# A change to a kernel

A Trainium2 kernel in raw Bass. Each change is traced through the code before it is run; then its result is given, and at the end why.

## The inputs

From the reference program:

~~~python
D_MODEL = 2048
BATCH = 1
SEQ = 256
DEPTH = 1
EPS = 1e-6
BLOCK = 128
NEG_INF = -1e30
MLA_HEADS = 8
MLA_NOPE = 128
MLA_ROPE = 64
MLA_V = 128
MLA_Q_RANK = 512
MLA_KV_RANK = 256
MLA_QK = MLA_NOPE + MLA_ROPE
ROPE_THETA = 10000.0
SWA_HEADS = 16
SWA_KV_HEADS = 2
SWA_HD = 64
SWA_GROUP = SWA_HEADS // SWA_KV_HEADS
WINDOW = 128
N_BUCKETS = 32
MAX_DISTANCE = 128
PEER_HEADS = 8
PEER_NKEYS = 128
PEER_N = PEER_NKEYS * PEER_NKEYS
PEER_DQ = 256
PEER_TOPK = 16
PEER_CHUNK = 64
MLA_OUT = MLA_HEADS * MLA_V
SWA_OUT = SWA_HEADS * SWA_HD
MIX_WIDTH = MLA_OUT + SWA_OUT
IN_SPLITS = (MLA_Q_RANK, MLA_KV_RANK, MLA_ROPE, SWA_HEADS * SWA_HD, SWA_KV_HEADS * SWA_HD, SWA_KV_HEADS * SWA_HD)
IN_COLS = sum(IN_SPLITS)
GRID_W = 64
DA_HEADS = 4
DA_HEAD_DIM = 128
DA_WIDTH = DA_HEADS * 2 * DA_HEAD_DIM
Q_BLOCK = 128
NA_HEADS = 8
NA_HEAD_DIM = 128
NA_WIDTH = NA_HEADS * NA_HEAD_DIM
NA_KH_MAX = 8
NA_KW = 16
D_FF = 4 * D_MODEL
N_BRANCHES = 2
IN_COLS_2 = sum(IN_SPLITS_2)
def setup_inputs(seed=0):
    out = dict(first_inputs(seed))
    for name, value in second_inputs(seed + 1).items():
        if name != "x":
            out[name + "_2"] = value
    return out
def setup_inputs(seed=0):
    import zlib
    import numpy as np
    out = dict(_drawn_inputs(seed))
    spreads = {}
    factors = {'swa_sinks': 2.759, 'lam_k1_2': 64.0, 'na_rpb_2': 4.796, 'lam_k2_2': 3.724}
    for name, (base, spread) in spreads.items():
        noise = np.random.default_rng([zlib.crc32(name.encode()), seed]).standard_normal(out[name].shape)
        drawn = base * np.exp(spread * noise) if base else spread * noise
        out[name] = __import__('jax').numpy.asarray(drawn.astype(out[name].dtype))
    for name, factor in factors.items():
        out[name] = (out[name] * factor).astype(out[name].dtype)
    return out
~~~

## The kernel

This version passes the check below. Parts that the changes do not touch are left out, as marked.

~~~python
import numpy as np
NPIECE = 1024
def threshold_rows():
    import math
    thr = [float(b) for b in range(17)]
    for j in range(1, 16):
        thr.append(float(math.ceil(16.0 * 8.0 ** (j / 16.0) - 1e-9)))
    thr[0] = -3.0e38
    return np.array(thr + [3.0e38], np.float32)
def constants():
    p = np.arange(128)
    c = np.zeros((128, 882), np.float32)
# ... lines 13 to 19 stand in the diff
    qc = p % 64
    start = np.clip(qc - 8, 0, 48)
    kc = np.arange(64)
    c[:, 514:578] = np.where((kc[None] >= start[:, None]) & (kc[None] < start[:, None] + 16), 0.0, -1e30)
    inv = (1.0 / (np.float32(10000.0) ** (np.arange(0, 128, 2, dtype=np.float32) / np.float32(128)))).astype(np.float32)
    ang = np.arange(256, dtype=np.float32)[:, None] * inv[None]
    c[:, 578:706] = np.cos(ang).astype(np.float32).reshape(2, 128, 64).transpose(1, 0, 2).reshape(128, 128)
# ... lines 27 to 30 left out
def build(nc, D, out):
# ... lines 32 to 36 left out
    i32, u32 = mybir.dt.int32, mybir.dt.uint32
# ... lines 38 to 40 left out
    with ExitStack() as ctx:
# ... lines 42 to 44 left out
        def sem(name):
            if name not in sems:
                sems[name] = ctx.enter_context(nc.semaphore(name))
            return sems[name]
# ... lines 49 to 53 left out
        BH = sb("BH", [128, 16, 256], f32r)
        BL = sb("BL", [128, 16, 256], f32r)
        R = sb("R", [128, 2, 2048])
        Y = sb("Y", [128, 2, 2048])
        M = sb("M", [128, 12288])
        PTb = sb("PTb", [128, 2, 512])
        TMP = sb("TMP", [128, 1024])
        C = sb("C", [128, 882])
        GC = sb("GC", [128, 92])
        GR = sb("GR", [128, 400])
        POS = sb("POS", [128, 322], i32)
# ... lines 65 to 71 stand in the diff
        iota16 = C[:, 866:882]
        Yf = Y[:, :, :].rearrange("p t n -> p (t n)")
        Rf = R[:, :, :].rearrange("p t n -> p (t n)")
        def bf(ap):
            return ap.bitcast(f32)
        def row2(a, n, src):
            return src[:, a:a + n].rearrange("p (t n) -> p t n", t=2)
        def hl(buf, k0=0):
# ... lines 80 to 99 left out
        V16 = M[:, 4096:4608].rearrange("p (t h k) -> p t h k", t=2, h=16)
        I16 = M[:, 4608:5120].rearrange("p (t h k) -> p t h k", t=2, h=16)
        I16u = I16.bitcast(u32)
        cand = M[:, 5120:7168].rearrange("p (h a b) -> p h a b", h=8, a=16)
        cmp_ = M[:, 7168:9216].rearrange("p (h k r) -> p h k r", h=8, k=16)
        W2 = M[:, 9216:9344].rearrange("p (h k) -> p h k", h=8)
        P2 = M[:, 9344:9472].rearrange("p (h k) -> p h k", h=8)
# ... lines 107 to 119 stand in the diff
        QA = M[:, 0:2048].rearrange("p (k n) -> p k n", k=8)
        KA = M[:, 2048:4096].rearrange("p (k n) -> p k n", k=8)
        VA = M[:, 4096:6144].rearrange("p (t n) -> p t n", t=2)
        VN = M[:, 6144:8192].rearrange("p (t n) -> p t n", t=2)
        QN = Yf[:, 0:2048].rearrange("p (k n) -> p k n", k=8)
        KN = Yf[:, 2048:4096].rearrange("p (k n) -> p k n", k=8)
# ... lines 126 to 162 left out
        s_vec = sem("vector_step")
        def walk(steps):
            count, latest, passed = {}, {}, {}
            def go(step, *a):
                if step in steps:
                    steps[step](*a)
            def up(engine, name):
                count[name] = count.get(name, 0) + 1
                latest[engine] = (sem(name), count[name])
                return latest[engine]
            def landing(name):
                count[name] = count.get(name, 0) + 16
                return (sem(name), count[name])
# ... lines 176 to 183 left out
            def fresh(engine, *toks):
                need = {}
                for s, v in flat(toks):
                    if v > max(passed.get((engine, s.name), 0), need.get(s.name, (s, 0))[1]):
                        need[s.name] = (s, v)
                for name, (s, v) in need.items():
                    passed[engine, name] = v
                return list(need.values())
# ... lines 192 to 202 left out
                def give(self, item, *toks):
                    self.free.append((item, list(toks)))
            tasks, idle = [], []
# ... lines 206 to 216 left out
            def wait_for(slots):
                while not slots.free:
                    yield
                return slots.free.pop(0)
# ... lines 221 to 238 left out
            misc = Slots([4, 5, 6, 7])
# ... lines 240 to 301 left out
            def transposed(srcs, bank, *toks):
                go("transpose", srcs, bank, fresh("PE", toks))
                return up("PE", "transposed")
            def trans_split(src, kts, hi, lo, gcol, toks, free, done, pause=True):
                for k0 in range(0, kts, 2):
                    bank, bfree = yield from wait_for(misc)
                    tk = transposed([src(k0 + i, t) for i in range(2) for t in range(2)], bank, toks, bfree)
# ... lines 309 to 311 left out
                    wa = fresh("ACT", tk, free)
                    th = up("ACT", "x_hi")
# ... lines 314 to 323 left out
            def sum_squares(src, junk, F, toks):
                ss, r = stat(2), stat(2)
                wa, ta = fresh("ACT", toks), up("ACT", "row_square")
                go("row_squares", src(0), src(1), junk(0), junk(1), ss, F, r, wa, fresh("DVE", toks), fresh("DVE", ta))
                return r, up("DVE", "root")
            def norm_T(src, F, g0, hi, lo, dst, toks, free, ssp=None, done=None, delay=0):
# ... lines 330 to 335 left out
                def later():
# ... lines 337 to 340 left out
                    def scaled(c):
                        if c < F:
                            wa, ta = fresh("ACT", tr, free), up("ACT", "row_scaled_a")
# ... lines 344 to 375 left out
            def evac2(pair, b, last, dst, *toks):
                wa, ta = fresh("ACT", last, toks), up("ACT", "out_a")
# ... lines 378 to 382 left out
            def attend(scores, U, nk, scale, sink, pslots, blocks, pv, finish, combine=None, per_head=None):
                bank, bfree = yield from wait_for(misc)
                tk = scores(bank, bfree)
                yield
                m, nm, sm, ri = stat(U), stat(U), stat(U), stat(U)
# ... lines 388 to 405 left out
                bank, bfree = yield from wait_for(misc)
                tk = transposed([ps[:, 128 * n:128 * n + 128] for n in range(blocks)], bank, te, bfree)
# ... lines 408 to 419 left out
                bank, bfree = yield from wait_for(misc)
                tk = pv(bank, PTb[:, pt, :], [tc, bfree])
# ... lines 422 to 426 left out
            t_gr, t_bd = landing("gain_rows_landed"), landing("table_landed")
# ... lines 428 to 431 left out
            for j in range(4):
                go("x_square", j, ssx, fresh("ACT", t_x[j]), fresh("DVE", t_x[j]))
# ... lines 434 to 439 stand in the diff
                td, t2, tk = {}, {}, {}
                def sub(n):
                    pair, qb, kb, c = chunks[n]
                    go("distance", n % 2, qb, kb, c, fresh("POOL", t_pos, t2[n - 2] if n >= 2 else x_read))
                    td[n] = up("POOL", "distance")
# ... lines 445 to 450 left out
                for n in range(13):
# ... lines 452 to 459 left out
                    bank, bfree = yield from wait_for(misc)
# ... lines 461 to 472 left out
            rows = Slots([row2(2048 + 1024 * i, 1024, Rf) for i in range(2)], x_read)
# ... lines 474 to 484 left out
            def k_side(te=te):
                ts, free = yield from wait_for(rows)
# ... lines 487 to 495 left out
                for k in range(2):
                    bank, bfree = yield from wait_for(misc)
                    tk = transposed([pad[:, t, k, d] for d in range(2) for t in range(2)], bank, tn, bfree)
# ... lines 499 to 508 left out
            def kpe_side(bank=bank, last=last):
# ... lines 510 to 514 left out
                bank, bfree = yield from wait_for(misc)
                go("kpe_turn", half, bank, fresh("PE", tc, bfree))
                tk = up("PE", "kpe_turned")
# ... lines 518 to 526 left out
            def q_side(ts, te, j):
# ... lines 528 to 530 left out
                for k0 in (0, 2):
                    bank, bfree = yield from wait_for(misc)
                    tk = transposed([ts[:, t, 128 * (k0 + i):128 * (k0 + i) + 128] for i in range(2) for t in range(2)],
# ... lines 534 to 547 left out
            def swa_unit(t, h0):
                U = 2 if t else 4
# ... lines 550 to 680 left out
            def mla_unit(t, h0):
                U = 2 if t else 4
# ... lines 683 to 704 left out
            everything = everyone()
# ... lines 706 to 723 left out
            everything = everyone()
            nA = norm_T(lambda t: R[:, t, :], 2048, 38, hl(AH), hl(AL), lambda t: Y[:, t, :], everything,
                        everything, ssp=ssr)
            nB = []
            for j in range(4):
                pair, b, last = gemm_t("peer_w_q", 8 * j, 16, AH, AL, nA)
                wa, ta = fresh("ACT", last, everything), up("ACT", "q_hi")
# ... lines 731 to 735 left out
            def sub_scores():
                for c in range(2):
                    i, split = piece("sub_keys", c)
                    for q4 in range(2):
                        for t in range(2):
                            bank, bfree = take(misc)
                            end = q4 == 1 and t == 1
                            go("sub_scores", i, c, q4, t, bank, end, split, fresh("PE", nB, bfree))
                            split = []
                            tk = used_up() if end else up("PE", "sub_scores")
                            go("sub_out", c, q4, t, bank, fresh("ACT", tk, norm_read))
                            te = up("ACT", "sub_out")
# ... lines 748 to 753 stand in the diff
                        go("top16", SC[:, t, hp, :], V16[:, t, hp, :], I16u[:, t, hp, :], fresh("DVE", t_sc, everything))
                        last = up("DVE", "top16")
# ... lines 756 to 762 stand in the diff
                            yield
                        go("candidates", t, h, fresh("DVE", last))
                        last = up("DVE", "candidates")
                    yield
                    for h in range(8):
                        go("top16", cand[:, h].rearrange("p a b -> p (a b)"), W2[:, h, :], P2u[:, h, :], fresh("DVE", last))
# ... lines 769 to 779 stand in the diff
                    a = up("DVE", "rank_halves")
                    for q in range(2):
                        for h in (0, 4):
                            hs = slice(h, h + 4)
                            go("rank_match", q, hs, fresh("DVE", a))
                            a = up("DVE", "rank_match")
                            yield
# ... lines 787 to 834 stand in the diff
                fetch(1)
                for _ in range(4):
                    yield
                yield from prepare(0)
            gel_slots = Slots([0, 1], everything)
            a_written = {}
            def u_post(pair, b, last, j):
                gi, gfree = take(gel_slots)
                go("gelu", gi, b, fresh("ACT", last, gfree))
                tg = up("ACT", "gelu")
# ... lines 845 to 849 left out
            def fetch(sc):
# ... lines 851 to 853 left out
            def prepare(sc):
                free = vdone.get(sc - 2)
                done = wB[sc] = []
                for k0 in range(0, 8, 2):
                    go("expert_gate", sc, k0, fresh("DVE", lt[sc]))
                    t1 = up("DVE", "expert_gate")
                    wa, th = fresh("ACT", t1, free, bar), up("ACT", "expert_hi")
# ... lines 861 to 866 left out
            for j in range(32):
                pair, b, last = gemm_t("peer_u", 8 * j, 16, AH, AL, nA)
                u_post(pair, b, last, j)
                if j == 0:
                    finish_tasks()
                    sub_scores()
                    q_read = latest["PE"]
# ... lines 874 to 890 left out
            everything = everyone()
            nA = norm_T(lambda t: R[:, t, :], 2048, 54, hl(AH), hl(AL), lambda t: Y[:, t, :], everything,
                        everything, ssp=ssr)
            rows = Slots([M[:, 8192 + 1024 * i:9216 + 1024 * i].rearrange("p (t n) -> p t n", t=2) for i in range(2)],
# ... lines 895 to 906 left out
            def qk_post(pair, b, last, name, dst, j):
                ts, free = take(rows)
                te = evac2(pair, b, last, lambda t: ts[:, t, :], free)
                def later():
                    yield
                    tt = []
# ... lines 913 to 916 left out
                    for k0 in (0, 2):
                        bank, bfree = yield from wait_for(misc)
                        tk = transposed([ts[:, t, 128 * (k0 + i):128 * (k0 + i) + 128] for i in range(2) for t in range(2)],
# ... lines 920 to 946 left out
            def na_unit(h):
                def scores(bank, bfree):
                    go("na_mask", h % 2, fresh("DVE", nb_t[h]))
                    tb = up("DVE", "na_masked")
                    go("na_scores", bank, h, fresh("PE", tdone["QN"], tdone["KN"], bfree, tb))
                    tk = up("PE", "scores")
# ... lines 953 to 965 left out
            def branch_a():
                yield from pipelined([da_unit(h, t) for h in range(4) for t in range(2)], 2)
                tt = []
# ... lines 969 to 1016 left out
            def mixed(j, tok):
                yield
                for i in range(2):
                    wa, th = fresh("ACT", tok, t_gate[7]), up("ACT", "mix_hi")
# ... lines 1021 to 1080 left out
            everything = everyone()
            go("load_post", "post_mlp", fresh("POOL", everything))
            t_gw = landing("post_landed")
            nA = norm_T(lambda t: R[:, t, :], 2048, 70, hl(AH), hl(AL), lambda t: Y[:, t, :], [t_R, everything],
                        everything, ssp=ssr)
            y_free = None
            rows = Slots([M[:, 4096 + 512 * i:4608 + 512 * i] for i in range(4)], everything)
# ... lines 1088 to 1138 left out
        def tensor_program(e):
            def mm(outp, l, r, start, stop):
                return e.matmul(outp, l, r, start=start, stop=stop)
# ... lines 1142 to 1225 left out
            def mla_scores(bank, t, h0, U, nk, ready):
# ... lines 1227 to 1240 left out
            def mla_pv(bank, pt, h0, U, nk, ready):
# ... lines 1242 to 1250 left out
            def sub_scores(i, c, q4, t, bank, end, split, ready):
# ... lines 1252 to 1256 left out
                for m in range(4):
# ... lines 1258 to 1260 left out
                    o = banks[bank][:, 128 * m:128 * m + 128]
                    mm(o, BH[:, hp, a], whi[:, s, w], True, False)
# ... lines 1263 to 1277 stand in the diff
                for c in range(2):
                    last = mm(banks[bank][:, 256 * c:256 * c + 256], QA[:, 2 * h + c, 128 * t:128 * t + 128],
# ... lines 1280 to 1296 left out
            def na_pv(bank, pt, h, ready):
                for mark in ready:
                    e.wait_ge(*mark)
                for t in range(2):
                    for kb in range(2):
                        last = mm(banks[bank][:, 128 * t:128 * t + 128],
                                  pt[:, 256 * t + 128 * kb:256 * t + 128 * kb + 128],
                                  VN[:, kb, 128 * h:128 * h + 128], kb == 0, kb == 1)
# ... lines 1305 to 1311 stand in the diff
                e.activation(o, x, func, **kw).then_inc(sem(name), 1)
            def consts(wpe, wact, wdve):
                for mark in wact:
                    e.wait_ge(*mark)
            def split(n):
# ... lines 1317 to 1319 left out
                e.activation(whi[:, n % NH, :], raw[:, n % NR, :], ACT.Copy).then_inc(s_hi, 1)
# ... lines 1321 to 1406 left out
            def sub_out(c, q4, t, bank, ready):
# ... lines 1408 to 1410 left out
                act(SC[:, t, h0:h0 + 4, :], banks[bank][:, :].rearrange("p (h n) -> p h n", h=4), ACT.Copy, "sub_out")
            def gate_exp(ready):
# ... lines 1413 to 1432 stand in the diff
                for m in range(2):
                    last = e.activation(gels[gi][:, 2 * m:2 * m + 2, :], b[m][:, :].rearrange("p (k n) -> p k n", k=2),
                                        ACT.Gelu_apprx_tanh)
                last.then_inc(sem("gelu"), 1)
            def expert_split(sc, k0, ready, _):
# ... lines 1438 to 1480 left out
            def up_hi(ts, k, ready):
                for mark in ready:
                    e.wait_ge(*mark)
                act(BH[:, k:k + 2, :], ts.rearrange("p (k n) -> p k n", k=2), ACT.Copy, "up_hi")
            walk({"consts": consts, "split": split, "x_square": x_square, "x_split": x_split, "row_squares": row_squares,
                  "row_scale": row_scale, "head_square": head_square, "evac2": evac2, "row_exp": row_exp,
# ... lines 1487 to 1493 stand in the diff
        def vector_program(e):
            at, turn = [0], [0]
            def then(instruction):
                at[0] += 1
                instruction.then_inc(s_vec, 1)
            def root(ss, n, F, y, mul=1.0):
# ... lines 1500 to 1503 left out
                e.wait_ge(s_vec, at[0])
                then(e.tensor_single_scalar(a.bitcast(i32), x.bitcast(i32), 1, ALU.logical_shift_right))
                e.wait_ge(s_vec, at[0])
                then(e.tensor_scalar(y.bitcast(i32), a.bitcast(i32), -1.0, 1597463007.0, ALU.mult, ALU.add))
                for i in range(3):
                    e.wait_ge(s_vec, at[0])
                    then(e.tensor_tensor(a, y, y, ALU.mult))
                    e.wait_ge(s_vec, at[0])
                    then(e.scalar_tensor_tensor(out=b, in0=a, scalar=-0.5, in1=x, op0=ALU.mult, op1=ALU.mult))
                    e.wait_ge(s_vec, at[0])
# ... lines 1514 to 1516 left out
                if mul != 1.0:
                    then(last)
                    e.wait_ge(s_vec, at[0])
# ... lines 1520 to 1524 left out
            def split(n):
                e.wait_ge(s_hi, n + 1)
                e.tensor_tensor(wlo[:, n % NH, :], raw[:, n % NR, :], bf(whi[:, n % NH, :]), ALU.subtract).then_inc(s_lo, 1)
            def x_square(j, ssx, _, landed):
# ... lines 1529 to 1531 left out
                e.tensor_tensor_reduce(out=Y[:, 1, c], in0=R[:, 1, c], in1=R[:, 1, c], scale=1.0, scalar=0.0, op0=ALU.mult,
                                       op1=ALU.add, accum_out=ssx[:, 1, j:j + 1]).then_inc(sem("x_square_v"), 1)
            def norm_stat(ssp, ss, F, r, ready):
# ... lines 1535 to 1537 left out
                e.wait_ge(s_vec, at[0])
                root(ss, 2, F, r).then_inc(sem("root"), 1)
            def row_squares(s0, s1, j0, j1, ss, F, r, _, ready, other):
# ... lines 1541 to 1544 left out
                e.wait_ge(s_vec, at[0])
# ... lines 1546 to 1553 left out
            def x_split(bank, hi, lo, g, _, ready):
# ... lines 1555 to 1557 left out
                if g is None:
                    e.tensor_tensor(lo, b, bf(hi), ALU.subtract).then_inc(sem("x_lo"), 1)
# ... lines 1560 to 1564 left out
            def head_scale(tmp, x, U, L, mul, ss, r, ready):
# ... lines 1566 to 1568 left out
                e.wait_ge(s_vec, at[0])
                then(root(ss, 2 * U, L, r, mul))
                e.wait_ge(s_vec, at[0])
# ... lines 1572 to 1682 left out
            def mla_out(bank, t, h0, U, ri, ready):
                for mark in ready:
                    e.wait_ge(*mark)
                e.tensor_tensor(heads(OM[:, t, :], 8)[:, h0:h0 + U, :], heads(banks[bank][:, 0:128 * U], U),
                                ri.unsqueeze(2).to_broadcast([128, U, 128]), ALU.mult).then_inc(sem("mla_out"), 1)
# ... lines 1688 to 1696 left out
            def q_scale(ssq, rq, ready):
# ... lines 1698 to 1700 left out
                e.wait_ge(s_vec, at[0])
                root(ssq[:, 0].rearrange("p t h -> p (t h)"), 16, 192, rq.rearrange("p t h -> p (t h)"),
                     192 ** -0.5).then_inc(sem("q_scale"), 1)
            def k_scale(ssk, sspe, rk, ready):
# ... lines 1705 to 1707 left out
                e.wait_ge(s_vec, at[0])
                root(ssk.rearrange("p t h -> p (t h)"), 16, 192, rk.rearrange("p t h -> p (t h)")).then_inc(sem("k_scale"), 1)
            def k_rows(x, r, ready):
                for mark in ready:
                    e.wait_ge(*mark)
                e.tensor_tensor(x, x, r.unsqueeze(2).to_broadcast([128, 4, 128]), ALU.mult).then_inc(sem("k_rows"), 1)
# ... lines 1714 to 1736 left out
            def top16(vals, outv, outi, ready):
# ... lines 1738 to 1740 left out
                e.wait_ge(s_vec, at[0])
                then(e.max_index(outi[:, 0:8], outv[:, 0:8], vals))
                e.wait_ge(s_vec, at[0])
                then(e.match_replace(vals, outv[:, 0:8], vals, -3.0e38))
                e.wait_ge(s_vec, at[0])
                then(e.max(outv[:, 8:16], vals))
                e.wait_ge(s_vec, at[0])
# ... lines 1748 to 1752 left out
            def candidates(t, h, ready):
# ... lines 1754 to 1756 left out
                e.tensor_tensor(cand[:, h], v4[:, h, 0, :].unsqueeze(2).to_broadcast([128, 16, 16]),
                                v4[:, h, 1, :].unsqueeze(1).to_broadcast([128, 16, 16]),
                                ALU.add).then_inc(sem("candidates"), 1)
            def gate_gap(ready):
                for mark in ready:
# ... lines 1762 to 1768 stand in the diff
                then(e.tensor_reduce(sm, w3, AX.X, ALU.add))
# ... lines 1770 to 1776 stand in the diff
                pu = [x.bitcast(u32) for x in pij]
                flatp = P2u.rearrange("p h k -> p (h k)")
                e.tensor_single_scalar(pu[0], flatp, 4, ALU.logical_shift_right)
                then(e.tensor_single_scalar(pu[1], flatp, 15, ALU.bitwise_and))
                e.wait_ge(s_vec, at[0])
                e.tensor_copy(pij[0], pu[0])
                e.tensor_copy(pij[1], pu[1]).then_inc(sem("rank_halves"), 1)
            def rank_match(q, hs, ready):
# ... lines 1785 to 1788 left out
                e.tensor_tensor(cmp_[:, hs], p_, io, ALU.is_equal).then_inc(sem("rank_match"), 1)
            def rank_pick(t, q, hs, ready):
# ... lines 1791 to 1793 left out
                e.tensor_tensor(cmp_[:, hs], cmp_[:, hs], i4[:, hs, q, :].unsqueeze(2).to_broadcast([128, 4, 16, 16]),
                                ALU.mult).then_inc(sem("rank_pick"), 1)
            def rank_sum(q, hs, ready):
                for mark in ready:
# ... lines 1798 to 1823 stand in the diff
            def expert_split(sc, k0, _, ready):
                for mark in ready:
                    e.wait_ge(*mark)
                o = 8 * (sc % 2) + k0
                e.tensor_tensor(BL[:, o:o + 2, :], glt[sc % 2][:, 256 * k0:256 * k0 + 512].rearrange("p (k n) -> p k n", k=2),
                                bf(BH[:, o:o + 2, :]), ALU.subtract).then_inc(sem("expert_lo"), 1)
# ... lines 1830 to 1838 left out
            def lam_(lam, le, ready):
# ... lines 1840 to 1842 left out
                e.wait_ge(s_vec, at[0])
                e.tensor_scalar(lam, lam, LAM0, None, ALU.add).then_inc(sem("lam"), 1)
            def da_combine(ps, ri, rl, lam, ready):
# ... lines 1846 to 1848 left out
                e.wait_ge(s_vec, at[0])
                then(e.tensor_scalar(ps[:, 256:512], ps[:, 256:512], rl, None, ALU.mult))
                e.wait_ge(s_vec, at[0])
                e.scalar_tensor_tensor(out=ps[:, 0:256], in0=ps[:, 0:256], scalar=ri[:, 0:1], in1=ps[:, 256:512],
                                       op0=ALU.mult, op1=ALU.subtract).then_inc(sem("da_combined"), 1)
            def na_mask(i, ready):
# ... lines 1855 to 1857 left out
                e.tensor_tensor(v, v, namask.unsqueeze(1).to_broadcast([128, 8, 64]), ALU.add).then_inc(sem("na_masked"), 1)
            def na_out(bank, h, ri, ready):
                for mark in ready:
                    e.wait_ge(*mark)
                e.tensor_tensor(QN[:, h, :].rearrange("p (t n) -> p t n", t=2),
                                banks[bank][:, 0:256].rearrange("p (t n) -> p t n", t=2),
                                ri.unsqueeze(2).to_broadcast([128, 2, 128]), ALU.mult).then_inc(sem("na_out"), 1)
# ... lines 1865 to 1869 left out
            def oa_norm(t, s8, s4, r, ready):
# ... lines 1871 to 1874 left out
                e.wait_ge(s_vec, at[0])
                s82 = s8.rearrange("p (h c) -> p h c", c=2)
                then(e.tensor_tensor(s4.unsqueeze(2), s82[:, :, 0:1], s82[:, :, 1:2], ALU.add))
                e.wait_ge(s_vec, at[0])
                then(root(s4, 4, 256, r, 1.0 - LAM0))
                e.wait_ge(s_vec, at[0])
# ... lines 1881 to 1896 left out
            def mix_split(j, m, _, ready):
# ... lines 1898 to 1900 left out
                e.tensor_tensor(AL[:, k, :], gate[j][:, m, :].rearrange("p (k n) -> p k n", k=2), bf(AH[:, k, :]),
                                ALU.subtract).then_inc(sem("mix_lo"), 1)
# ... lines 1903 to 1906 left out
            def post_add(t, c, r, ready):
                for mark in ready:
                    e.wait_ge(*mark)
                e.scalar_tensor_tensor(out=R[:, t, c], in0=Y[:, t, c], scalar=r[:, t:t + 1], in1=R[:, t, c], op0=ALU.mult,
                                       op1=ALU.add).then_inc(sem("post_add"), 1)
# ... lines 1912 to 1915 left out
            def up_lo(ts, k, ready):
                for mark in ready:
                    e.wait_ge(*mark)
                e.tensor_tensor(BL[:, k:k + 2, :], ts.rearrange("p (k n) -> p k n", k=2), bf(BH[:, k:k + 2, :]),
                                ALU.subtract).then_inc(sem("up_lo"), 1)
# ... lines 1921 to 1926 left out
            walk({"consts": consts, "split": split, "x_square": x_square, "norm_stat": norm_stat, "row_squares": row_squares,
                  "row_scale": row_scale, "x_split": x_split, "head_scale": head_scale, "rope": rope, "evac2": evac2,
                  "row_max": row_max, "sink_gap": sink_gap, "row_inv": row_inv, "copy_pt_v": copy_pt, "one_hot": one_hot,
                  "bias_mask": bias_mask, "angles": angles, "pad_k": pad_k, "square_sum": square_sum, "swa_out": swa_out,
                  "mla_out": mla_out, "gain_rows": gain_rows, "gain_row": gain_row, "q_scale": q_scale,
# ... lines 1932 to 1938 stand in the diff
                  "post_gain": post_gain, "post_add": post_add, "relu_square": relu_square, "up_lo": up_lo,
                  "down_add": down_add})
        def gpsimd_program(e):
            def load_inputs(BD):
                e.dma_start(GC[:, :], D["gain_cols"]).then_inc(sem("gain_cols_landed"), 16)
                e.dma_start(POS[:, :], D["pos"]).then_inc(sem("pos_landed"), 16)
                e.dma_start(GR[:, :], D["gain_rows"]).then_inc(sem("gain_rows_landed"), 16)
                e.dma_start(BD, D["table"]).then_inc(sem("table_landed"), 16)
            def distance(i, qb, kb, c, ready):
# ... lines 1948 to 1951 left out
                e.tensor_tensor(dist[i], pq, pk, ALU.subtract).then_inc(sem("distance"), 1)
# ... lines 1953 to 1955 left out
                e.memset(ts, 0.0).then_inc(sem("zeroed"), 1)
            def reload_x(ready):
# ... lines 1958 to 1967 stand in the diff
                h = j % 2
                e.dma_start(D["scr_a"][j // 2, :, 1024 * h:1024 * h + 1024],
                            gels[gi].rearrange("p k n -> p (k n)")).then_inc(sem(f"gelu_stored{gi}"), 16)
            def fetch(sc, ready):
                i = sc % 2
# ... lines 1973 to 1980 stand in the diff
                    e.wait_ge(*mark)
                e.dma_start(lamb, D["lam"]).then_inc(sem("lam_landed"), 16)
            def na_bias(h, ready):
                for mark in ready:
                    e.wait_ge(*mark)
                e.dma_start(nbs[h % 2], D["na_bias"][h, :, :]).then_inc(sem(f"na_bias_landed{h % 2}"), 16)
            def load_post(name, ready):
                for mark in ready:
# ... lines 1989 to 1995 stand in the diff
                for j in range(4):
                    c = slice(512 * j, 512 * j + 512)
                    e.dma_start(R[:, :, c], x_v[:, :, c]).then_inc(sem(f"x_landed{j}"), 16)
                e.dma_start(C[:, :], D["consts"]).then_inc(sem("consts_landed"), 16)
            def load_piece(m):
# ... lines 2001 to 2003 left out
                e.dma_start(raw[:, m % NR, :], D[name][k, :, :]).then_inc(s_raw[m % NR], 16)
# ... lines 2005 to 2016 left out
        def _(e):
            sync_program(nc.sync)
        @block.gpsimd
        def _(e):
            gpsimd_program(nc.gpsimd)
        @block.scalar
        def _(e):
            scalar_program(nc.scalar)
        @block.vector
        def _(e):
            vector_program(nc.vector)
        @block.tensor
        def _(e):
# ... lines 2030 to 2044 left out
def kernel(**inputs):
# ... lines 2046 to 2049 left out
    I = {k: np.asarray(v) for k, v in inputs.items()}
# ... lines 2051 to 2096 left out
    nc = bacc.Bacc("TRN2", target_bir_lowering=False, num_devices=1)
    arrays, D = {}, {}
    for n, a in A.items():
# ... lines 2100 to 2106 stand in the diff
    r = run(nc, [arrays], core_ids=[0])
    return r.results[0]["out_0"].reshape(1, 256, 2048)
~~~

## The check

Each version is built for the chip and then run in the instruction-level simulator with its race detector on. The run must end, and the outputs must be finite and agree with the reference within bounds. A version can fail by a data race, a semaphore race, a deadlock, NaN or inf, wrong values, a read of memory that it has not written, or a refusal by the build. The simulator fills memory that was never written with NaN and refuses most reads of bytes that still belong to an earlier tile. The race detector takes semaphore waits and drains, with what follows from them, as order. Queue order serves between TensorE's matmuls and transposes, except in the row-tile case below; on another engine it does not order a compute instruction's write after an earlier compute instruction's read, whatever the distance. It also counts as data races, when nothing orders them, two engines on one PSUM bank and 32-partition quadrant, reads included; two matmuls from different row tiles of one tiling mode into one bank and quadrant; and two Pool instructions in which different Q7 cores both read or both write the same 16 partitions, the cores being counted from each operand's start partition. A wait on an engine's compute instruction covers its earlier compute instructions. Most reads of SBUF or PSUM bytes last written under another tensor's name are refused, padding included.

## Change 1, to the kernel above

~~~diff
--- before.py
+++ after.py
@@ -13,7 +13,8 @@
     c[:, 0:128] = np.eye(128)
     c[:, 128:256] = np.where(p[None, :] <= p[:, None], 0.0, -1e30)
     c[:, 256:384] = np.where(p[None, :] > p[:, None], 0.0, -1e30)
-    c[:, 384:512] = p[None, :]
+    c[:, 384] = p
+    c[:, 385] = 128 + p
     thr = threshold_rows()
     c[:, 512] = thr[p % 32]
     c[:, 513] = thr[p % 32 + 1]
@@ -65,7 +66,7 @@
         ST = sb("ST", [128, NST])
         RT = sb("RT", [128, 2, 48])
         banks = [ctx.enter_context(nc.psum_tensor(f"bank{i}", [128, 512], f32)) for i in range(8)]
-        ident, causal, upper, iota = C[:, 0:128], C[:, 128:256], C[:, 256:384], C[:, 384:512]
+        ident, causal, upper, token = C[:, 0:128], C[:, 128:256], C[:, 256:384], C[:, 384:386]
         namask = C[:, 514:578]
         cos2 = C[:, 578:706].rearrange("p (t j) -> p t j", t=2)
         sin2 = C[:, 706:834].rearrange("p (t j) -> p t j", t=2)
@@ -107,13 +108,9 @@
         P2u = P2.bitcast(u32)
         pij = [M[:, 9472 + 128 * i:9600 + 128 * i] for i in range(2)]
         idg = [M[:, 9728 + 128 * i:9856 + 128 * i] for i in range(3)]
-        IDT = M[:, 10240:11008].rearrange("p (a t) -> p a t", a=3)
-        OA = BH[:, 0:4, :].rearrange("p (s x) (y n) -> p s (x y) n", s=2, y=2)
-        OBh = BH[:, 4:8, :].rearrange("p (s x) (y n) -> p s (x y) n", s=2, y=2)
-        OBl = BH[:, 8:12, :].rearrange("p (s x) (y n) -> p s (x y) n", s=2, y=2)
-        gh, gl_ = BH[:, 12, :], M[:, 11008:11264]
-        stg = [Yf[:, 0:4096].rearrange("p (i t) -> p i t", t=32),
-               M[:, 4096:8192].rearrange("p (i t) -> p i t", t=32)]
+        GT = [M[:, 10240 + 256 * i:10368 + 256 * i] for i in range(2)]
+        EID = [M[:, 10368 + 256 * i:10496 + 256 * i].bitcast(u32) for i in range(2)]
+        blank = M[:, 11904:12160]
         gels = [M[:, 2048 + 1024 * i:3072 + 1024 * i].rearrange("p (k n) -> p k n", k=4) for i in range(2)]
         glt = [M[:, 4096 * (1 + i):4096 * (1 + i) + 2048] for i in range(2)]
         gtt = [M[:, 4096 * (1 + i) + 2048:4096 * (1 + i) + 4096] for i in range(2)]
@@ -434,6 +431,11 @@
                 x_sq += [up("ACT", "x_square_a"), up("DVE", "x_square_v")]
             go("consts", fresh("PE", t_c, t_gc), fresh("ACT", t_c, t_gc), fresh("DVE", t_c, t_gc))
             nA = norm_T(lambda t: R[:, t, :], 2048, 0, hl(AH), hl(AL), lambda t: Y[:, t, :], x_sq, x_sq, ssp=ssx)
+            go("gate_blank")
+            t_blank = up("POOL", "gate_blank")
+            for c in range(8):
+                go("gate_clear", c, fresh("POOL", t_blank))
+                t_clear = landing("gate_cleared")
             bias_done = []
             def bias_gen():
                 chunks = [(pair, qb, kb, c) for pair, (qb, kb) in enumerate([(0, 0), (1, 0), (1, 1)]) for c in range(4)]
@@ -748,6 +750,16 @@
                             misc.give(bank, te)
                             t_sc.append(te)
             g_written = []
+            def scatter(t, ready):
+                landed = t_clear
+                for h in range(8):
+                    for k in range(16 * h, 16 * h + 16):
+                        go("gate_scatter", t, k, fresh("POOL", ready, landed if k % 16 == 0 else None))
+                        mark = landing("gate_scattered")
+                        if k % 2:
+                            yield
+                    landed = mark
+                g_written.append(landed)
             def routing():
                 for t in range(2):
                     for hp in range(16):
@@ -756,7 +768,6 @@
                         yield
                 go("i16_cast", fresh("DVE", last))
                 last = up("DVE", "i16_cast")
-                t_id = []
                 for t in range(2):
                     for h in range(8):
                         if h == 4:
@@ -769,11 +780,11 @@
                         last = up("DVE", "top16")
                         yield
                     sm, ri = stat(8), stat(8)
-                    go("gate_gap", fresh("DVE", last, t_id))
+                    go("gate_gap", fresh("DVE", last))
                     a = up("DVE", "gate_gap")
                     go("gate_exp", fresh("ACT", a))
                     a = up("ACT", "gate_exp")
-                    go("gate_norm", sm, ri, fresh("DVE", a))
+                    go("gate_norm", t, sm, ri, fresh("DVE", a))
                     tg = up("DVE", "gate_norm")
                     yield
                     go("rank_halves", fresh("DVE", last))
@@ -787,48 +798,13 @@
                             go("rank_pick", t, q, hs, fresh("DVE", a))
                             a = up("DVE", "rank_pick")
                             yield
-                            go("rank_sum", q, hs, fresh("DVE", a, t_id))
+                            go("rank_sum", q, hs, fresh("DVE", a))
                             a = up("DVE", "rank_sum")
                             yield
-                    bank, bfree = yield from wait_for(misc)
-                    tk = transposed(idg, bank, a, tg, bfree)
-                    t_id = [tk]
-                    go("ids_out", t, bank, fresh("ACT", tk, everything))
-                    tc = up("ACT", "ids_out")
-                    misc.give(bank, tc)
-                    yield
-                wa, th = fresh("ACT", tc, q_read), up("ACT", "gate_hi")
-                go("gate_split", wa, fresh("DVE", th))
-                ready = [up("DVE", "gate_lo"), latest["PE"]]
-                ofree, sfree, tb = {}, {}, {}
-                def build_hot(g, k):
-                    go("gate_hot", g, k, fresh("DVE", ready, ofree.get(g - 2), q_read))
-                    tb[g] = up("DVE", "gate_hot")
-                held = {}
-                def multiply(g):
-                    bank, bfree = yield from wait_for(misc)
-                    go("gate_mm", g, bank, fresh("PE", tb[g], bfree))
-                    ofree[g] = up("PE", "gate_mm")
-                    held[g] = bank
-                def keep(g):
-                    go("gate_out", g, held[g], fresh("ACT", ofree[g], sfree.get(g // 8 - 2), ready))
-                    tev = up("ACT", "gate_out")
-                    misc.give(held[g], tev)
-                    if g % 8 == 7:
-                        c = g // 8
-                        go("gate_store", c, fresh("POOL", tev))
-                        sfree[c] = landing(f"gate_stored{c % 2}")
-                        g_written.append(sfree[c])
-                for g in range(65):
-                    if g < 64:
-                        build_hot(g, 0)
-                    if g > 0:
-                        yield from multiply(g - 1)
-                    yield
-                    if g < 64:
-                        build_hot(g, 2)
-                    if g > 0:
-                        keep(g - 1)
+                    go("expert_ids", t, fresh("DVE", a))
+                    tasks.append(scatter(t, [tg, up("DVE", "expert_ids")]))
+                    yield
+                while len(g_written) < 2:
                     yield
                 bar.append(everyone())
                 fetch(0)
@@ -1263,15 +1239,6 @@
                     mm(o, BH[:, hp, a], wlo[:, s, w], False, False)
                     last = mm(o, BL[:, hp, a], whi[:, s, w], False, True)
                 last.then_inc(s_used if end else sem("sub_scores"), 1)
-            def gate_mm(g, bank, ready):
-                i = g % 2
-                for mark in ready:
-                    e.wait_ge(*mark)
-                for k in range(4):
-                    o = banks[bank][:, 128 * k:128 * k + 128]
-                    mm(o, OBh[:, i, k, :], OA[:, i, k, :], True, False)
-                    last = mm(o, OBl[:, i, k, :], OA[:, i, k, :], False, True)
-                last.then_inc(sem("gate_mm"), 1)
             def da_scores(bank, h, t, ready):
                 for mark in ready:
                     e.wait_ge(*mark)
@@ -1305,7 +1272,7 @@
                 last.then_inc(sem("weighed"), 1)
             walk({"consts": consts, "mm": gemm_piece, "mm_t": gemm_t_piece, "transpose": transpose, "bias_mm": bias_mm,
                   "kpe_mm": kpe_mm, "kpe_turn": kpe_turn, "swa_scores": swa_scores, "swa_pv": swa_pv,
-                  "mla_scores": mla_scores, "mla_pv": mla_pv, "sub_scores": sub_scores, "gate_mm": gate_mm,
+                  "mla_scores": mla_scores, "mla_pv": mla_pv, "sub_scores": sub_scores,
                   "da_scores": da_scores, "da_pv": da_pv, "na_scores": na_scores, "na_pv": na_pv})
         def scalar_program(e):
             def act(o, x, func, name, **kw):
@@ -1413,20 +1380,6 @@
                 for mark in ready:
                     e.wait_ge(*mark)
                 act(idg[2], idg[2], ACT.Exp, "gate_exp")
-            def ids_out(t, bank, ready):
-                for mark in ready:
-                    e.wait_ge(*mark)
-                act(IDT[:, :, 128 * t:128 * t + 128], banks[bank][:, 0:384].rearrange("p (a t) -> p a t", a=3), ACT.Copy,
-                    "ids_out")
-            def gate_split(ready, _):
-                for mark in ready:
-                    e.wait_ge(*mark)
-                act(gh, IDT[:, 2, :], ACT.Copy, "gate_hi")
-            def gate_out(g, bank, ready):
-                for mark in ready:
-                    e.wait_ge(*mark)
-                act(stg[(g // 8) % 2][:, :, 4 * (g % 8):4 * (g % 8) + 4],
-                    banks[bank][:, :].rearrange("p (t i) -> p i t", t=4), ACT.Copy, "gate_out")
             def gelu(gi, b, ready):
                 for mark in ready:
                     e.wait_ge(*mark)
@@ -1487,7 +1440,7 @@
                   "sink_exp": sink_exp, "copy_pt_a": copy_pt, "rope_tables": rope_tables, "scaled_cols": scaled_cols,
                   "kpe_out": kpe_out, "kpe_in": kpe_in, "square": square, "kpe_square": kpe_square,
                   "residual_square": residual_square, "q_split": q_split, "sub_out": sub_out, "gate_exp": gate_exp,
-                  "ids_out": ids_out, "gate_split": gate_split, "gate_out": gate_out, "gelu": gelu,
+                  "gelu": gelu,
                   "expert_split": expert_split, "lam_exp": lam_exp, "cols": cols, "da_out": da_out,
                   "head_cols": head_cols, "gate_sigmoid": gate_sigmoid, "mix_split": mix_split,
                   "junk_square": junk_square, "relu": relu, "up_hi": up_hi})
@@ -1762,7 +1715,7 @@
                     e.wait_ge(*mark)
                 e.tensor_tensor(idg[2].rearrange("p (h k) -> p h k", h=8), W2, W2[:, :, 0:1].to_broadcast([128, 8, 16]),
                                 ALU.subtract).then_inc(sem("gate_gap"), 1)
-            def gate_norm(sm, ri, ready):
+            def gate_norm(t, sm, ri, ready):
                 for mark in ready:
                     e.wait_ge(*mark)
                 w3 = idg[2].rearrange("p (h k) -> p h k", h=8)
@@ -1770,7 +1723,8 @@
                 e.wait_ge(s_vec, at[0])
                 then(e.reciprocal(ri, sm))
                 e.wait_ge(s_vec, at[0])
-                e.tensor_tensor(w3, w3, ri.unsqueeze(2).to_broadcast([128, 8, 16]), ALU.mult).then_inc(sem("gate_norm"), 1)
+                e.tensor_tensor(GT[t].rearrange("p (h k) -> p h k", h=8), w3, ri.unsqueeze(2).to_broadcast([128, 8, 16]),
+                                ALU.mult).then_inc(sem("gate_norm"), 1)
             def rank_halves(ready):
                 for mark in ready:
                     e.wait_ge(*mark)
@@ -1798,26 +1752,19 @@
                     e.wait_ge(*mark)
                 e.tensor_reduce(idg[q].rearrange("p (h k) -> p h k", h=8)[:, hs], cmp_[:, hs], AX.X,
                                 ALU.add).then_inc(sem("rank_sum"), 1)
-            def gate_split(_, ready):
-                for mark in ready:
-                    e.wait_ge(*mark)
-                e.tensor_tensor(gl_, IDT[:, 2, :], bf(gh), ALU.subtract).then_inc(sem("gate_lo"), 1)
-            def gate_hot(g, k0, ready):
-                i = g % 2
-                for mark in ready:
-                    e.wait_ge(*mark)
-                for k in (k0, k0 + 1):
-                    tt = 4 * g + k
-                    e.tensor_scalar(OA[:, i, k, :], iota, IDT[:, 0, tt:tt + 1], None, ALU.is_equal)
-                    for ob, gg in ((OBh, bf(gh)), (OBl, gl_)):
-                        last = e.tensor_scalar(ob[:, i, k, :], iota, IDT[:, 1, tt:tt + 1], gg[:, tt:tt + 1], ALU.is_equal,
-                                               ALU.mult)
-                last.then_inc(sem("gate_hot"), 1)
+            def expert_ids(t, ready):
+                for mark in ready:
+                    e.wait_ge(*mark)
+                then(e.scalar_tensor_tensor(out=idg[0], in0=idg[0], scalar=128.0, in1=idg[1], op0=ALU.mult, op1=ALU.add))
+                e.wait_ge(s_vec, at[0])
+                then(e.tensor_scalar(idg[0], idg[0], 256.0, token[:, t:t + 1], ALU.mult, ALU.add))
+                e.wait_ge(s_vec, at[0])
+                e.tensor_copy(EID[t], idg[0]).then_inc(sem("expert_ids"), 1)
             def expert_gate(sc, k0, ready):
                 for mark in ready:
                     e.wait_ge(*mark)
-                a = glt[sc % 2].rearrange("p (k c t) -> p k c t", k=8, c=8)
-                g = gtt[sc % 2].rearrange("p (c k t) -> p k c t", k=8, c=8)
+                a = glt[sc % 2].rearrange("p (k t) -> p k t", k=8)
+                g = gtt[sc % 2].rearrange("p (k t) -> p k t", k=8)
                 for k in (k0, k0 + 1):
                     last = e.tensor_tensor(a[:, k], a[:, k], g[:, k], ALU.mult)
                 last.then_inc(sem("expert_gate"), 1)
@@ -1932,7 +1879,7 @@
                   "k_scale": k_scale, "k_rows": k_rows, "spread_kpe": spread_kpe, "residual": residual,
                   "q_split": q_split, "top16": top16, "i16_cast": i16_cast, "candidates": candidates,
                   "gate_gap": gate_gap, "gate_norm": gate_norm, "rank_halves": rank_halves, "rank_match": rank_match,
-                  "rank_pick": rank_pick, "rank_sum": rank_sum, "gate_split": gate_split, "gate_hot": gate_hot,
+                  "rank_pick": rank_pick, "rank_sum": rank_sum, "expert_ids": expert_ids,
                   "expert_gate": expert_gate, "expert_split": expert_split, "lam_dots": lam_dots, "lam": lam_,
                   "da_combine": da_combine, "na_mask": na_mask, "na_out": na_out, "oa_square": oa_square,
                   "oa_norm": oa_norm, "gated": gated, "gate_sum": gate_sum, "mix_split": mix_split,
@@ -1958,10 +1905,20 @@
                 for mark in ready:
                     e.wait_ge(*mark)
                 e.dma_start(R[:, :, :], x_v).then_inc(sem("x_again"), 16)
-            def gate_store(c, ready):
-                for mark in ready:
-                    e.wait_ge(*mark)
-                e.dma_start(D["scr_g"][c, :, :], stg[c % 2].rearrange("p i t -> p (i t)")).then_inc(sem(f"gate_stored{c % 2}"), 16)
+            def gate_blank():
+                e.memset(blank, 0.0).then_inc(sem("gate_blank"), 1)
+            def gate_clear(c, ready):
+                for mark in ready:
+                    e.wait_ge(*mark)
+                rows = D["scr_g"].rearrange("(c p r) t -> c p r t", c=8, p=128)
+                e.dma_start(rows[c], blank.unsqueeze(1).to_broadcast([128, 16, 256])).then_inc(sem("gate_cleared"), 16)
+            def gate_scatter(t, k, ready):
+                for mark in ready:
+                    e.wait_ge(*mark)
+                e.indirect_dma_start(out=D["scr_g"].rearrange("e (t o) -> (e t) o", o=1),
+                                     out_offset=bass.IndirectOffsetOnAxis(ap=EID[t][:, k:k + 1], axis=0),
+                                     in_=GT[t][:, k:k + 1], in_offset=None, compute_op=ALU.add
+                                     ).then_inc(sem("gate_scattered"), 16)
             def gelu_store(j, gi, ready):
                 for mark in ready:
                     e.wait_ge(*mark)
@@ -1973,8 +1930,8 @@
                 for mark in ready:
                     e.wait_ge(*mark)
                 e.dma_start(glt[i], D["scr_a"][sc, :, :]).then_inc(sem(f"gelu_fetched{i}"), 16)
-                e.dma_start(gtt[i].rearrange("p (c n) -> p c n", c=8),
-                            D["scr_g"][:, :, 256 * sc:256 * sc + 256].rearrange("c p n -> p c n")
+                e.dma_start(gtt[i].rearrange("p (k t) -> p k t", k=8),
+                            D["scr_g"][1024 * sc:1024 * sc + 1024, :].rearrange("(k p) t -> p k t", p=128)
                             ).then_inc(sem(f"gate_fetched{i}"), 16)
             def load_lam(ready):
                 for mark in ready:
@@ -1989,7 +1946,8 @@
                     e.wait_ge(*mark)
                 e.dma_start(grow, D[name].partition_broadcast(128)).then_inc(sem("post_landed"), 16)
             walk({"load_inputs": load_inputs, "distance": distance, "zero": zero, "reload_x": reload_x,
-                  "gate_store": gate_store, "gelu_store": gelu_store, "fetch": fetch, "load_lam": load_lam,
+                  "gate_blank": gate_blank, "gate_clear": gate_clear, "gate_scatter": gate_scatter,
+                  "gelu_store": gelu_store, "fetch": fetch, "load_lam": load_lam,
                   "na_bias": na_bias, "load_post": load_post})
         def sync_program(e):
             def load_inputs(_):
@@ -2100,7 +2058,7 @@
         a = np.ascontiguousarray(a)
         arrays["in_" + n] = a
         D[n] = nc.dram_tensor("in_" + n, a.shape, mybir.dt.from_np(a.dtype), kind="ExternalInput").ap()
-    D["scr_g"] = nc.dram_tensor("scr_g", (8, 128, 4096), mybir.dt.float32, kind="Internal").ap()
+    D["scr_g"] = nc.dram_tensor("scr_g", (16384, 256), mybir.dt.float32, kind="Internal").ap()
     D["scr_a"] = nc.dram_tensor("scr_a", (16, 128, 2048), mybir.dt.float32, kind="Internal").ap()
     o = nc.dram_tensor("out_0", (256, 2048), mybir.dt.float32, kind="ExternalOutput").ap()
     build(nc, D, o)
~~~

### Trace

1. Hunks in order.
- C[:,384:512]: iota becomes two token columns, p and 128+p; `token` replaces `iota`.
- IDT, OA, OBh, OBl, gh, gl_ and stg go. GT, EID and `blank` come, all in M.
- Start: `gate_blank` memset, then eight `gate_clear` DMAs on semaphore gate_cleared.
- `scatter(t, ready)` generator: 128 indirect DMAs per t on semaphore gate_scattered.
- `routing`: waits on t_id go; the transposes, ids_out, split, hot, mm, out and store go; `expert_ids` and `tasks.append(scatter(...))` come.
- PE, ACT: gate_mm, ids_out, gate_split and gate_out removed.
- DVE: gate_norm writes GT[t]; expert_ids new; expert_gate views changed.
- Pool: gate_blank, gate_clear, gate_scatter; fetch reads scr_g rows; scr_g is (16384, 256).

2. Space and shapes. GT[0] is M[10240:10368], EID[0] 10368:10496, GT[1] 10496:10624, EID[1] 10624:10752, blank 11904:12160. Nothing overlaps among them, and idg ends at 10112. M does not grow. C keeps 882 columns, and 384 and 385 are written.

3. Index arithmetic. expert_ids computes a*128+b, then *256 + token. The largest is 16383*256+255 = 4194303, below 2^24, so the fp32 datapath is exact and the copy to u32 is exact. Row e = 128a+b. The store places GELU block j at scr_a[j//2], half j%2, four k of 128, so expert = 1024*sc + 128*k + p. Fetch takes `scr_g[1024*sc:...]` as "(k p) t -> p k t", the same order. The old layout also had partition b and eight a per sc. Values agree.

4. Clear. `(c p r) t` is 8*128*16 = 16384 rows; the source is blank broadcast 16 times, which a DMA source may be. `fresh("POOL", t_blank)` makes the first clear wait for the memset. Eight landings give gate_cleared = 128, and only t_clear = 128 is waited for, with all eight issued: exact. Whether another phase-one buffer uses M[11904:12160] before the clears land stands in omitted lines; nothing printed shows it.

5. Do removed waits expose DVE writes? gate_gap of t=1 writes idg[2], read by gate_norm of t=0. Its wait `last` is a t=1 top16 increment, later on DVE than gate_norm, so it covers it. rank_sum of t=1 writes idg[0], read by the expert_ids of t=0; `a` there is a t=1 rank_pick, later as well. t_id guarded the PE read of idg, which is gone. GT and EID have a slot per t, so the t=1 writes do not touch bytes that scatter(0) is reading. expert_ids chains its three instructions through s_vec. Closed.

6. Duplicates within one scatter. Column k sends one element per partition; the token differs per partition, so the 128 indices are unique. That satisfies the Trainium skill's DMA page on unique indices. Within one head, the 16 choices are distinct pairs, so distinct experts. Two heads may choose the same expert for one token, so the accumulates of head h+1 must wait for all of head h. The same page says that an accumulate reads and writes later, and another write in between is lost.

7. The head wait, taken alone. `landed = mark` after 16 scatters: mark = 256 when 16 DMAs are issued. At h=1, k=16, Pool waits for 256 with exactly 16 issued: exact. Would this stay so for h=7? Alone, 1792 after 112 DMAs: exact too.

8. Is scatter(0) alone? `tasks.append(scatter(t, ...))` for t=0 occurs while routing goes on to t=1. scatter yields after each odd k: 64 yields. Printed yields of the t=1 pass: one at h==4, one after candidates, eight in top16, one after gate_norm, about twelve in rank match/pick/sum, about 24 to 26 in all. The task stepper is omitted, but routing's `while len(g_written) < 2: yield` can only end if other tasks advance while routing yields, so some rotation exists. With one step per round, scatter(0) has issued roughly 50 of its 128 when scatter(1) is appended.

9. Run the overlap. Both use `landing("gate_scattered")`, one shared counter. Say scatter(0) is at k=62,63 and ends head 3: mark = N, where N is 16 times all DMAs issued so far. `if k % 2: yield` then yields before head 4. scatter(1) takes its turn and issues two DMAs, raising the promised total to N+32. Then scatter(0) resumes at k=64 and Pool waits `gate_scattered >= N` with two later DMAs possibly in flight. Can the later ones meet the wait? The DMA page says that each DMA's sixteen +1 increments come from engines finishing independently, and that with two DMAs in flight on one semaphore the wait can pass before the earlier one has landed. So N can be reached by partial increments of scatter(1)'s pair while a head-3 DMA is unfinished.

10. Does a line close it? scatter(1)'s own DMAs wait for its `ready`, t_clear and its own head marks only. At k=0 it waits for 128 on gate_cleared, on another semaphore, so it does not drain scatter(0). Being on the same Pool queue gives no completion order. Could interleaving happen only between heads? The yield after each pair makes it occur mid-head and also right at the boundary, where mark is already taken. `fresh` records N as passed and adds nothing. No printed line closes it. The two scatters' targets are disjoint by token, so the crossing itself does not overwrite; but the next head of the same t may then meet its predecessor's unlanded accumulate.

11. Remaining places. fetch presumably waits for g_written (its lines are omitted). The largest mark is 256*16 = 4096, when every DMA has been issued: exact at the end. gtt[1] covers GT and EID, reused only after that wait. Unordered scatters inside one head touch distinct words; how the detector bounds an indirect destination is not stated. A deadlock is unlikely, since each wait names something earlier in the walk. Accumulation issued from Pool is the software path, as required.

12. Weighing. Layout, indices and values hold. The fault met first is the shared gate_scattered counter: once scatter(0) and scatter(1) overlap, a head's wait can be met by the other task's increments. It depends on the unseen stepper rotating step by step, which the routing loop suggests. The forecast is a semaphore race; a data race report on scr_g is the next possibility, and a pass remains possible should the tasks not overlap.

Verdict before the run: it fails with a semaphore race (chance of passing: 30 in 100).

### Result

The version failed with a semaphore race.

~~~text
SemaphoreRace: Pool (I-2609) waits for semaphore $187 gate_scattered >= 1248, which can be met by Pool (I-2509) (incremented it to 784), Pool (I-2512) (incremented it to 800), Pool (I-2517) (incremented it to 816), Pool (I-2520) (incremented it to 832), Pool (I-2523) (incremented it to 848), Pool (I-2526) (incremented it to 864), Pool (I-2529) (incremented it to 880), Pool (I-2532) (incremented it to 896), Pool (I-2535) (incremented it to 912), Pool (I-2538) (incremented it to 928), Pool (I-2541) (incremented it to 944), Pool (I-2544) (incremented it to 960), Pool (I-2547) (incremented it to 976), Pool (I-2550) (incremented it to 992), Pool (I-2553) (incremented it to 1008), Pool (I-2556) (incremented it to 1024), Pool (I-2561) (incremented it to 1040), Pool (I-2564) (incremented it to 1056), Pool (I-2567) (incremented it to 1072), Pool (I-2570) (incremented it to 1088), Pool (I-2573) (i
~~~

## Trying a fix

Step 9 found this fault. Pool's `gate_scattered` >= 1248 counts 78 DMAs, which fits 64 of scatter(0) and 14 of scatter(1). Increments from 784 on are listed before the message is cut. Each `t` needs its own semaphore; both scatters can then overlap.

~~~diff
--- before.py
+++ after.py
@@ -756,5 +756,5 @@
                     for k in range(16 * h, 16 * h + 16):
                         go("gate_scatter", t, k, fresh("POOL", ready, landed if k % 16 == 0 else None))
-                        mark = landing("gate_scattered")
+                        mark = landing(f"gate_scattered{t}")
                         if k % 2:
                             yield
@@ -1919,5 +1919,5 @@
                                      out_offset=bass.IndirectOffsetOnAxis(ap=EID[t][:, k:k + 1], axis=0),
                                      in_=GT[t][:, k:k + 1], in_offset=None, compute_op=ALU.add
-                                     ).then_inc(sem("gate_scattered"), 16)
+                                     ).then_inc(sem(f"gate_scattered{t}"), 16)
             def gelu_store(j, gi, ready):
                 for mark in ready:
~~~

On its own semaphore each scatter waits at a head's start for exactly the DMAs it has issued, 256 per head, and issues the next only after that wait; the final marks are 2048 each. One more semaphore is needed. The remaining risks are a data race hidden so far: on `scr_g`, if the detector takes an indirect destination as its whole range, or on `blank`, whose other users may stand in omitted lines. A pass is somewhat more likely than not. Chance of passing: 70 in 100.

The patched version passed the check.

The run confirms that the counter per `t` cures the race, in the simulator and not on a chip, with both scatters still free to overlap and nothing given up. "Each `t` needs its own semaphore" is too strong: appending the second scatter once the first is done would serve, at the cost of that overlap. "At a head's start" does not hold for head 0, whose mark is `t_clear`.

## Why change 1 failed

The Trainium skill's DMA page gives the rule: two DMAs in flight on one semaphore can satisfy a wait before the earlier has landed. Before the change, `gate_stored{c % 2}` was safe because chunk c's `gate_out` waited for the store of chunk c-2. On a chip, where two heads of a token choose one expert, the next head's accumulate may meet an unlanded one and an addition is lost.

The trace in hindsight. The forecast was right, and steps 8 to 10 decided it. Step 9's example, a mark taken at the end of head 3 followed by a pair from `scatter(1)`, fits the message's count, and step 8's "roughly 50 of its 128" fits too: with two DMAs a turn in each task, `scatter(0)` had issued 64 - 14 = 50 when `scatter(1)` began. The list starts at 784 because Pool had already waited for 768, the mark of `scatter(0)`'s head 2. One detail of step 10 is false, without effect on the forecast: `scatter(1)` emits no wait on gate_cleared at k=0, because `scatter(0)` has already passed 128 on Pool and `fresh` drops a mark already passed. Step 8 inferred the rotation from the wait loop because the stepper was left out; the result confirms that the tasks overlap. Step 4's doubt about other users of `blank`, and step 11's about indirect destinations and the omitted wait before `fetch`, are settled for the simulator by the patched version, which keeps those lines. Step 12's second possibility, a data race on scr_g, did not appear in the patched version's run.

To carry over. When a change puts DMA chains into tasks that can interleave, check that every DMA whose increment a wait's mark does not count is ordered after that wait, or after the increments that the mark counts; a yield between taking a mark and waiting on it lets another task's DMAs fill a shared count.
